# A change to a kernel

A Trainium2 kernel in raw Bass. Each change is traced through the code before it is run; then its result is given, and at the end why.

## The inputs

From the reference program:

~~~python
D_MODEL = 1024
BATCH = 1
SEQ = 1024
DEPTH = 2
GRID_W = 64
CTX_LEN = 256
CHUNK = 64
LN_EPS = 1e-5
GLA_WIDTH = D_MODEL // 2
GLA_HEADS = 4
GLA_DV = GLA_WIDTH // GLA_HEADS
GLA_DK = GLA_DV // 2
GLA_GATE_RANK = 16
GLA_GATE_NORM = 16.0
GLA_SIZES = (GLA_HEADS * GLA_DK, GLA_HEADS * GLA_DK, GLA_WIDTH, GLA_WIDTH, GLA_GATE_RANK, GLA_GATE_RANK)
GLA_COLS = sum(GLA_SIZES)
RWKV_WIDTH = D_MODEL // 2
RWKV_HEAD_DIM = 64
RWKV_HEADS = RWKV_WIDTH // RWKV_HEAD_DIM
RWKV_DECAY_RANK = 64
RWKV_ICLR_RANK = 64
RWKV_DECAY_SCALE = 0.6065306597
RWKV_GN_EPS = 64e-5
RWKV_SIZES = (RWKV_WIDTH, RWKV_WIDTH, RWKV_WIDTH, RWKV_WIDTH, RWKV_DECAY_RANK, RWKV_DECAY_RANK, RWKV_ICLR_RANK, RWKV_ICLR_RANK)
RWKV_COLS = sum(RWKV_SIZES)
EVEN_IN = GLA_COLS + RWKV_COLS
EVEN_OUT = GLA_WIDTH + RWKV_WIDTH
MLSTM_INNER = 2 * D_MODEL
MLSTM_HEADS = 4
MLSTM_DH = MLSTM_INNER // MLSTM_HEADS
QKV_BLOCK = 4
CONV_K = 3
kernel_name = 'hybrid_gla_rwkv7_mlstm_prefix_flow_block'
~~~

The reference program's inputs, by name, type and shape:

~~~text
x: float32 [1, 1024, 1024]
c: float32 [1, 1024]
ctx: float32 [1, 256, 1024]
c_ctx: float32 [1024]
mod_w: float32 [2, 1024, 3072]
mod_b: float32 [2, 3072]
ln_g: float32 [2, 1024]
ln_b: float32 [2, 1024]
e_w_in: float32 [1, 1024, 3872]
e_w_out: float32 [1, 1024, 1024]
gla_wa2_f: float32 [1, 16, 256]
gla_ba_f: float32 [1, 256]
gla_wa2_b: float32 [1, 16, 256]
gla_ba_b: float32 [1, 256]
gla_norm_g: float32 [1, 128]
rwkv_mu: float32 [1, 2304]
rwkv_w0_f: float32 [1, 512]
rwkv_ww2_f: float32 [1, 64, 512]
rwkv_w0_b: float32 [1, 512]
rwkv_ww2_b: float32 [1, 64, 512]
rwkv_a0_f: float32 [1, 512]
rwkv_wa2_f: float32 [1, 64, 512]
rwkv_a0_b: float32 [1, 512]
rwkv_wa2_b: float32 [1, 64, 512]
rwkv_k_k: float32 [1, 512]
rwkv_k_a: float32 [1, 512]
rwkv_r_k: float32 [1, 512]
rwkv_gn_g: float32 [1, 512]
rwkv_gn_b: float32 [1, 512]
o_w_in: float32 [1, 1024, 4096]
o_w_out: float32 [1, 2048, 1024]
ml_conv_w: float32 [1, 3, 3, 1, 2048]
ml_conv_b: float32 [1, 2048]
ml_wq: float32 [1, 512, 4, 4]
ml_wk: float32 [1, 512, 4, 4]
ml_wv: float32 [1, 512, 4, 4]
ml_wi_f: float32 [1, 6144, 4]
ml_bi_f: float32 [1, 4]
ml_wf_f: float32 [1, 6144, 4]
ml_bf_f: float32 [1, 4]
ml_wi_b: float32 [1, 6144, 4]
ml_bi_b: float32 [1, 4]
ml_wf_b: float32 [1, 6144, 4]
ml_bf_b: float32 [1, 4]
ml_norm_g: float32 [1, 2048]
ml_skip: float32 [1, 2048]
~~~

## The kernel

This version passes the check below. Parts that the changes do not touch are left out, as marked.

~~~python
from itertools import count as count_from
from contextlib import ExitStack, contextmanager
import numpy as np
import concourse.bass as bass
from concourse import mybir
F32 = mybir.dt.float32
F32R = mybir.dt.float32r
I32 = mybir.dt.int32
ALU = mybir.AluOpType
ACT = mybir.ActivationFunctionType
P = 128
D = 1024
CTX = 256
SEQ = 1024
T = CTX + SEQ
# ... lines 16 to 18 left out
CH = 128
NCH = T // CH
CTXCH = CTX // CH
# ... lines 22 to 33 left out
HEADS1 = 4
DH = 512
# ... lines 36 to 42 left out
    one = np.float32
# ... lines 44 to 60 left out
    at, n = {}, 0
    for k, v in constants().items():
        at[k] = (n, n + v.shape[1])
# ... lines 64 to 111 left out
GCOLS = 3 * D // GROUPS4
# ... lines 113 to 123 left out
        last = pe.transpose(G.PS[:, bank + i // 4, (i % 4) * P:(i % 4 + 1) * P], modrow[:, i * P:(i + 1) * P], G.c("ident"))
    return last
def mod_columns(dve, G, bank, layer):
    src = G.PS[:, bank:bank + 2, :].rearrange("p a b -> p (a b)")[:, 0:GCOLS].rearrange("p (i g r) -> p g i r", g=GROUPS4, r=32)
# ... lines 128 to 130 left out
    g, at, n, _ = GATE_PIECES[piece]
# ... lines 132 to 145 left out
def front_program(nc, A, G, xnat, hi, lo, w, wlr, win, modw, modb, modrow, gates_sb, full, rows, c_rows, cols1):
    PS = G.PS
# ... lines 148 to 153 left out
    sems = ("consts x_in c_in c_ps rows_in zeroed modb_in w0 w1 w2 w3 mod_k cols cols_sb cond_sb mod_ps mod_row vec_ps vec_sb gates_ps gate_row "
            "gate_ps gate_sb stored w_in small_in turned taken hi_ok lo_dve lo_pool")
    with phase(nc, sems) as (block, s):
# ... lines 157 to 195 left out
        def _(pe):
# ... lines 197 to 224 left out
            for n, (k, at, m) in enumerate(jobs):
# ... lines 226 to 230 left out
                if n == COLS_AT:
# ... lines 232 to 234 left out
                    for h in range(2):
                        turned = pe.transpose(PS[:, 0, P * (h + 1):P * (h + 1) + q], rows[0:q, 1 + h, :], G.c("ident")[0:q, 0:q])
# ... lines 237 to 320 left out
    PS = G.PS
# ... lines 322 to 365 left out
def project_split(pe, PS, bank, wh, wl, hh, hl, pieces, at=0):
# ... lines 367 to 373 left out
def flat(PS, bank, rows=P, n=T):
    return PS[0:rows, bank:bank + 3, :].rearrange("p a b -> p (a b)")[:, 0:n]
# ... lines 376 to 418 left out
def values_phase(nc, A, G, hi, lo, free, win, w, wh, wl, wvh, wvl, wlr):
# ... lines 420 to 423 left out
    PS = G.PS
    sems = ("w_in0 w_in1 first_hi first_lo hi_ok lo_pool lr_ps lg_ok m_in0 m_in1 mod_k zeroed modb_in mod_row vec_ps vec_sb gate_ps gate_sb "
            "v_ps v_sb v_out0 v_out1 small step")
    with phase(nc, sems) as (block, s):
        w_in, m_in, v_out = [s["w_in0"], s["w_in1"]], [s["m_in0"], s["m_in1"]], [s["v_out0"], s["v_out1"]]
        def part(q):
# ... lines 430 to 544 left out
def project_phase(nc, A, G, xnat, hi, lo, LW, LA):
    win = A.p["e_w_in"][0].rearrange("(k p) n -> p k n", p=P)
    with ExitStack() as ctx:
# ... lines 548 to 559 left out
        more = sb("pair_bufs", [P, 6, T])
        bufs = [free[:, (2 + i) * T:(3 + i) * T] for i in range(6)] + [more[:, i] for i in range(6)]
        sg, aa, rt, kt, (K, R, kk, khs) = bufs[0:2], bufs[2:4], bufs[4:6], bufs[6:8], bufs[8:12]
        wab = sb("w_pair_lr", [P, 2, P])
        PL = sb("PL", [P, 2, NCH])
        half, ka1 = sb("half", [P, 2]), sb("ka1", [P, 4])
        mus, keep = sb("mix_mus", [P, 18, 4]), sb("mix_keep", [P, 18])
        blk = sb("blocks_out", [P, NCH, 2, 32])
        PS = G.PS
# ... lines 569 to 585 left out
        last = len(TILES0) - 1
        sems = ("w_in0 w_in1 hi_ok lo_ok prod evicted mixed posted stored0 stored1 step consts lr_in k_in r_in v_in "
                "pp_ps by_act by_dve sq_ok c_ok ln_ok root e_ok pl_ok ready0 ready1 rk_ok kh_ok st0 st1 st_pl st_bonus pstep half_ok blk_st")
        with phase(nc, sems) as (block, s):
# ... lines 590 to 743 left out
            def _(act):
# ... lines 745 to 787 left out
                for n in range(last + 1):
# ... lines 789 to 793 left out
                    src = flat(PS, 3 * (n % 2))
# ... lines 795 to 836 left out
                        prep_step.add(dve.tensor_tensor_scan(o, G.c("ones"), x, 0.0, ALU.mult, ALU.add))
# ... lines 838 to 928 left out
def rwkv_units(nc, A, G):
    with ExitStack() as ctx:
# ... lines 931 to 936 left out
        G.cst_rwkv = sb("cst_rwkv", [P, G.ends[4] - G.ends[3]])
        U, Ut, tmp = sb("blocks", [P, 32, 32]), sb("blocks_t", [P, 32, 32]), sb("block_tmp", [P, 256])
        XQ, XE = sb("inv_first", [P, NCH, 64]), sb("inv_other", [P, NCH, 32])
# ... lines 940 to 947 left out
        PS = G.PS
        loads = " ".join(f"ld{c}" for c in range(NCH))
        sems = (loads + " consts once zero bx_ps bx_sb kx_ps kx_sb rk_sb nat_ps nat_sb z_ps z_sb rel_in inv_ok zt_ok zu_st zt_st x_in y32_ps y32_sb "
# ... lines 951 to 958 left out
        def part(c, at, d=0, n=P):
# ... lines 960 to 976 left out
        with phase(nc, sems) as (block, s):
# ... lines 978 to 1065 left out
            def _(pe):
# ... lines 1067 to 1111 left out
                def y32(n):
# ... lines 1113 to 1119 left out
                    for j in range(HC):
                        for h in range(2):
                            i = 2 * j + h
                            c = slots(n).start + j
                            for b in range(2):
                                for d in range(2):
                                    k1, k2 = PAIRED[d][b]
                                    first = XQ[block32(k1), i, 32 * (k1 % 2):32 * (k1 % 2) + 32] if b == d else XE[block32(k1), i]
                                    last = pe.matmul(PS[block32(k2), 0, 32 * i:32 * i + 32], N[block32(k1), 0, d, c, h, block32(k2)],
                                                     first, start=True, stop=True)
# ... lines 1130 to 1368 left out
                def root(p, i):
                    t, w = pieces(piece(p, i))
                    act.wait_ge(s["vr_ps"], 3 * p + i + 1)
                    act.activation(sq[:, t], PS[:, stat_bank(p, piece(p, i)), 0:w], ACT.Ln, scale=1.0 / 64, bias=eps[:]).then_inc(s["vr_sb"], 1)
                    if i == 2:
                        act.wait_ge(s["vr_sb"], 3 * (p + 1))
                        act.activation(sq[:], sq[:], ACT.Exp, scale=-0.5).then_inc(s["rt_ok"], 1)
# ... lines 1376 to 1577 left out
def gla_units(nc, A, G):
    with ExitStack() as ctx:
# ... lines 1580 to 1592 left out
        PS = G.PS
        TURNED = [(0, CTX), (CTX, T)]
        sems = ("zero bl_zero next_in third_bank s_zero eps_ok lgr_ok st_in0 st_in1 nat_in0 nat_in1 v_in0 v_in1 sg_in0 sg_in1 x_ps x_sb log_ok sum_ok a_ok turned begun ready scored merged "
# ... lines 1596 to 1617 left out
        SPANS = [(0, 8), (8, NCH)]
        SCORE_ORDER = [[8, 9, 0, 1, 2, 3, 4, 5, 6, 7], list(range(NCH))]
        def half(u):
# ... lines 1621 to 1625 left out
        def rows(d):
# ... lines 1627 to 1632 left out
        with phase(nc, sems) as (block, s):
# ... lines 1634 to 1686 left out
            def _(pe):
# ... lines 1688 to 1744 left out
                def turn(h):
                    pe.wait_ge(s["ready"], level_ready(h, NLEV))
                    pe.wait_ge(s["vr_sb"], 3 * (h + 1))
                    if h + 1 < GLA_HEADS:
                        pe.wait_ge(s["base_sb"], h + 2)
                    for j in range(3):
                        if j == 2:
                            pe.wait_ge(s["kn_sb"], 3 * h + 1)
                        for i, c in enumerate(chunks(j)):
                            last = pe.transpose(PS[:, prep_bank(j), i * P:(i + 1) * P], k[:, h % 2, c * CH:(c + 1) * CH], G.c("ident"))
                        last.then_inc(s["kn_ps"], 1)
# ... lines 1756 to 1797 left out
                def variance(h):
                    if h == GLA_HEADS - 1:
                        pe.wait_ge(s["ln_ok"], h)
                    for i in range(3):
                        t, m = piece(i)
                        pe.wait_ge(s["squared"], 3 * h + i + 1)
                        pe.matmul(PS[:, 3 + i, 0:m], G.c("ones"), sq[:, h % 2, t], start=True, stop=True).then_inc(s["var_ps"], 1)
# ... lines 1805 to 1837 left out
            def _(act):
                step = Steps(act, s["act_step"])
                def backward(h):
# ... lines 1841 to 1844 left out
                    for j, dst in enumerate((q, k)):
                        for lo, hi in TURNED:
                            act.activation(dst[rows(1), h % 2, lo:hi], nat[rows(1), h % 2, j, lo:hi][:, ::-1], ACT.Copy).then_inc(s["turned"], 1)
                def gate_in(h):
                    if h:
                        act.wait_ge(s["a_ok"], h)
# ... lines 1851 to 1857 left out
                def log_in(h):
                    act.activation(l[:], l[:], ACT.Ln, bias=G.c("ones")[:, 0:1]).then_inc(s["log_ok"], 1)
                def decays(h):
# ... lines 1861 to 1863 left out
                    act.activation(total(0), x[:], ACT.Exp, scale=1.0 / 16).then_inc(s["a_ok"], 1)
                def queries(h):
                    act.wait_ge(s["ready"], level_ready(h, NLEV))
                    if h == 0:
                        act.wait_ge(s["zero"], 4)
                    else:
                        act.wait_ge(s["o_ps"], 3 * h)
                    act.activation(qd[rows(0), 0], q[rows(0), h % 2], ACT.Copy).then_inc(s["qd_ok"], 1)
                    for lo, hi in TURNED:
                        act.activation(qd[rows(1), 1, lo:hi], q[rows(1), h % 2, lo:hi][:, ::-1], ACT.Copy).then_inc(s["qd_ok"], 1)
# ... lines 1874 to 1887 left out
                def blocks(h):
                    act.wait_ge(s["merged"], NF * (h + 1))
                    if h == 0:
                        act.wait_ge(s["zero"], 2)
# ... lines 1892 to 1899 left out
                def far(h):
                    act.wait_ge(s["scored"], level_scored(h, NF))
                    if h == 0:
                        act.wait_ge(s["zero"], 2)
# ... lines 1904 to 1921 left out
                def log_var(h):
                    act.wait_ge(s["var_ps"], 3 * h + 3)
                    act.activation(sq[:, h % 2], flat(PS, 3), ACT.Ln, scale=1.0 / P, bias=eps[:]).then_inc(s["ln_ok"], 1)
                def root(h):
                    act.wait_ge(s["ln_ok"], h + 1)
                    if h < GLA_HEADS - 1:
                        act.activation(sq[:, h % 2], sq[:, h % 2], ACT.Exp, scale=-0.5).then_inc(s["root"], 1)
                    else:
                        for i in range(3):
                            t, m = piece(i)
                            act.activation(sq[:, h % 2, t], sq[:, h % 2, t], ACT.Exp, scale=-0.5).then_inc(s["root"], 1)
# ... lines 1933 to 1974 left out
            def _(pool):
                pool.memset(AT[:, 0].rearrange("p d c t -> p (d c t)"), 0.0).then_inc(s["zero"], 1)
                pool.wait_ge(s["zero"], 1)
                pool.memset(AT[:, 1].rearrange("p d c t -> p (d c t)"), 0.0).then_inc(s["zero"], 1)
                pool.wait_ge(s["zero"], 2)
                pool.memset(qd[rows(1), 0], 0.0).then_inc(s["zero"], 1)
                pool.wait_ge(s["zero"], 3)
                pool.memset(qd[rows(0), 1], 0.0).then_inc(s["zero"], 1)
            @block.vector
            def _(dve):
# ... lines 1985 to 1989 left out
                def first(h):
                    dve.wait_ge(s["a_ok"], h + 1)
                    dve.wait_ge(s["turned"], 4 * (h + 1))
# ... lines 1993 to 2007 left out
                def merge(h, lv):
# ... lines 2009 to 2014 left out
                    dve.copy_predicated(BL[:, h % 2],
                                        G.c(f"parted{LEVELS[lv]}").bitcast(I32)[:, None, :].broadcast_to([P, 2 * NCH, BLK]),
                                        flat(PS, 0).rearrange("p (c t) -> p c t", t=BLK)).then_inc(s["merged"], 1)
# ... lines 2018 to 2074 left out
def out0_phase(nc, A, G, w_out, x_of, xnew, extra):
    with ExitStack() as ctx:
# ... lines 2077 to 2087 left out
        PS = G.PS
        def whole(buf, u):
            return buf[:, 2 * (u % 2):2 * (u % 2) + 2, :].rearrange("p a (k t) -> p (a k) t", t=P)
        sems = ("y_in0 y_in1 y_in2 y_in3 t_in0 t_in1 w_in0 w_in1 wh_ok wl_ok yh_ok yl_ok th_ok tl_ok row_in x_in0 x_in1 x_in2 used tile_used "
                "taken summed mean_ok root added stored step eps_ok extra_in")
        FIRST = 4
        with phase(nc, sems) as (block, s):
# ... lines 2095 to 2102 left out
            def _(sp):
# ... lines 2104 to 2122 left out
                for j in range(2, KT):
# ... lines 2124 to 2129 left out
                    if j == 3:
                        sp.dma_start(gate[:], A.gates_d[0:2].rearrange("g p n -> p g n")).then_inc(s["row_in"], 16)
                        for i, v in enumerate(("ln_g", "ln_b")):
                            sp.dma_start(ln[:, i], A.p[v][0:1, :].broadcast_to([P, D])).then_inc(s["row_in"], 16)
# ... lines 2134 to 2175 left out
            def _(dve):
                step = Steps(dve, s["step"])
                def take(n):
                    if n >= FIRST:
                        dve.wait_ge(s["tile_used"], n - FIRST + 1)
                        dve.wait_ge(s["added"], n - 3)
                    gt = gate[:, 1 if n < CTXCH else 0]
                    dve.tensor_tensor(r[:, n % 4], PS[:, 2 * (n % 4):2 * (n % 4) + 2, :].rearrange("p a b -> p (a b)"), gt,
                                      ALU.mult).then_inc(s["taken"], 1)
# ... lines 2185 to 2206 left out
                dve.wait_ge(s["row_in"], 48)
# ... lines 2208 to 2220 left out
                def root(n):
                    act.wait_ge(s["mean_ok"], n + 1)
                    if n >= 2:
                        act.wait_ge(s["added"], n - 1)
                    act.activation(rstd[:, n % 2, 0:1], mv[:, n % 2, 1:2], ACT.Sqrt, bias=eps[:]).then_inc(s["root"], 1)
# ... lines 2226 to 2253 left out
def out1_phase(nc, A, G, B, w_out, x_of, store):
    with ExitStack() as ctx:
# ... lines 2256 to 2269 left out
        PS = G.PS
# ... lines 2271 to 2275 left out
        def half(buf, u):
            a = 2 * ((u + 2) % 3)
            return buf[:, a:a + 2, :].rearrange("p a (k t) -> p (a k) t", t=P)
        sems = ("y_in0 y_in1 y_in2 y_in3 t_in0 t_in1 w_in0 w_in1 wh_ok wl_ok yh_ok yl_ok th_ok tl_ok row_in x_in0 x_in1 used half_used "
                "taken summed mean_ok root added stored0 stored1 stored2 step eps_ok")
        with phase(nc, sems) as (block, s):
# ... lines 2282 to 2290 left out
            def _(sp):
# ... lines 2292 to 2306 left out
                for k in range(2, NT1):
# ... lines 2308 to 2314 left out
                    if k == 6:
                        sp.dma_start(gate, A.gates_d[2]).then_inc(s["row_in"], 16)
                        for i, v in enumerate(("ln_g", "ln_b")):
                            sp.dma_start(ln[:, i], A.p[v][1:2, :].broadcast_to([P, D])).then_inc(s["row_in"], 16)
# ... lines 2319 to 2363 left out
            def _(dve):
                step = Steps(dve, s["step"])
                def take(n):
                    if n >= FIRST:
                        dve.wait_ge(s["half_used"], 2 * (n - FIRST + 1))
                    if n >= 3:
                        dve.wait_ge(stored[n % 3], 16 * (n // 3))
                    dve.tensor_tensor(r[:, n % 3], PS[:, 2 * (n % 4):2 * (n % 4) + 2, :].rearrange("p a b -> p (a b)"), gate,
                                      ALU.mult).then_inc(s["taken"], 1)
# ... lines 2373 to 2394 left out
                dve.wait_ge(s["row_in"], 48)
# ... lines 2396 to 2399 left out
            def _(act):
                def high(u):
                    act.wait_ge(t_in[u % 2], 16 * (u // 2 + 1))
                    slot_used(act, u)
                    act.activation(half(yh, u), raw_half(u), ACT.Copy).then_inc(s["th_ok"], 1)
                def root(n):
                    act.wait_ge(s["mean_ok"], n + 1)
                    if n >= 2:
                        act.wait_ge(s["added"], n - 1)
                    act.activation(rstd[:, n % 2, 0:1], mv[:, n % 2, 1:2], ACT.Sqrt, bias=eps[:]).then_inc(s["root"], 1)
# ... lines 2410 to 2435 left out
            def _(pool):
                for u in range(UNITS):
                    pool.wait_ge(s["th_ok"], u + 1)
                    slot_used(pool, u)
                    pool.tensor_tensor(half(yl, u), raw_half(u), half(yh, u).bitcast(F32), ALU.subtract).then_inc(s["tl_ok"], 1)
PADW = GRID_W + 2
QSCALE = float(DH) ** -0.5
def mlstm_inputs(nc, A, G, B):
    TILES = NT1
    with ExitStack() as ctx:
# ... lines 2446 to 2462 left out
        PS = G.PS
# ... lines 2464 to 2467 left out
        def high_part(eng, i, src=None):
            return eng.activation(wh[i][:], w[:, i] if src is None else src, ACT.Copy)
        def low_part(eng, i, src=None):
# ... lines 2471 to 2479 left out
        sems = ("zero w_in0 w_in1 hi_ok lo_ok bd_ok bdt_ps bdt_sb fold_ps fold_sb bqk_sb xm_ps xm_sb padded "
                "z_ps z_sb conv_ok xc_ok kh_ok kl_ok q_ps qh_ok ql_ok v_ps v_sb gate_ps gate_sb step z_st v_st0 v_st1 x_st0 x_st1 k_st q_st bias_in")
        with phase(nc, sems) as (block, s):
            w_in, v_st, x_st = [s["w_in0"], s["w_in1"]], [s["v_st0"], s["v_st1"]], [s["x_st0"], s["x_st1"]]
            @block.sync
            def _(sp):
                load_w(sp, 1, w_in[1])
                for t in range(TILES):
# ... lines 2488 to 2497 left out
                    sp.dma_start(B.xc_d[t], xc[:, t % 2, CTX:]).then_inc(x_st[t % 2], 16)
# ... lines 2499 to 2506 left out
                    if t == 0:
                        sp.wait_ge(s["zero"], 1)
# ... lines 2509 to 2518 left out
            def _(pe):
# ... lines 2520 to 2585 left out
                for g in range(GROUPS4):
                    rows = slice(32 * g, 32 * g + 32)
# ... lines 2588 to 2591 left out
            def _(act):
# ... lines 2593 to 2598 left out
                def x_out(t):
# ... lines 2600 to 2603 left out
                    else:
                        act.wait_ge(s["zero"], 1)
                    act.activation(padl[:, 1:ROWS + 1, 1:GRID_W + 1], flat(PS, 0)[:, CTX:].rearrange("p (r w) -> p r w", w=GRID_W), ACT.Copy)
                    act.activation(padc[:, 1:CTX + 1], flat(PS, 0)[:, 0:CTX], ACT.Copy).then_inc(s["padded"], 1)
                    if t >= 2:
                        act.wait_ge(s["gate_ps"], t - 1)
                    act.activation(xm[:, i], flat(PS, 0), ACT.Copy).then_inc(s["xm_sb"], 1)
                def turn(t):
                    act.wait_ge(s["bdt_ps"], t + 1)
                    act.activation(BDT.rearrange("p a b -> p (a b)"), PS[:, 7, 0:3 * P], ACT.Copy).then_inc(s["bdt_sb"], 1)
                turn(0)
                x_out(0)
                for t in range(TILES):
# ... lines 2617 to 2622 left out
                    act.activation(sz, flat(PS, 3)[:, 0:SEQ], ACT.Silu).then_inc(s["z_sb"], 1)
# ... lines 2624 to 2665 left out
            def _(dve):
# ... lines 2667 to 2689 left out
                dve.memset(padl[:].rearrange("p a b -> p (a b)"), 0.0).then_inc(s["zero"], 1)
                dve.wait_ge(s["zero"], 1)
# ... lines 2692 to 2723 left out
TQ = SEQ // P
# ... lines 2725 to 2727 left out
def mlstm_heads(nc, A, G, B):
# ... lines 2729 to 2731 left out
        both = [c, 0, 1]
# ... lines 2733 to 2750 left out
        return slot(1 - minor(c) if j in (0, 1, c) else (0 if j < c else 1), c, j) - merged_at(c)
    NG = NCH // 2
    AX = mybir.AxisListType.X
# ... lines 2754 to 2759 stand in the diff
            return ctx.enter_context(nc.sbuf_tensor(n, s, t))
        QH, QL = (sb(n, [P, 2, 4, PQ], F32R) for n in ("Q_hi", "Q_lo"))
        KH, KL = (sb(n, [P, 4, T], F32R) for n in ("K_hi", "K_lo"))
        vraw, sx = G.vraw, G.sx
        VH, VL = sb("V_hi", [P, NCH, 4 * P], F32R), sb("V_lo", [P, NCH, 4 * P], F32R)
        cols, floor = sb("head_cols", [P, 2, NCH, HEADS1, 2]), sb("floor", [P, 2, NCH, HEADS1])
        pcol = sb("head_params", [P, NT1, TILE_PARAMS])
        Mrow = sb("M_row", [P, 2, SEQ])
        sz = sb("sz_in", [P, 4, SEQ // 2])
# ... lines 2769 to 2771 left out
        sums, least = sb("weight_sums", [P, 2, 2, P]), sb("least", [P, 2, 2, P])
        dg = sb("diag_arg", [P, 2, 2, P])
        H = sb("H", [P, TQ, DH])
# ... lines 2775 to 2777 left out
        PS = G.PS
        def carve(t, pattern, i):
            return t[:].rearrange(pattern)[:, i * T:(i + 1) * T]
# ... lines 2781 to 2787 stand in the diff
            least_in = [s["least_in0"], s["least_in1"]]
            k_in, q_in = [s[f"k_in{g}"] for g in range(NG)], [s["q_in0"], s["q_in1"]]
            def low_values(eng, h):
                for kt in range(4):
                    q = slice(kt * P, kt * P + P)
                    eng.wait_ge(s["v_hi"], 4 * h + kt + 1)
                    eng.tensor_tensor(VL[:, :, q], vraw[:, kt], VH[:, :, q].bitcast(F32), ALU.subtract).then_inc(s["v_lo"], 1)
            def rows_in(eng, h):
                eng.dma_start(Mrow[:].rearrange("p d t -> p (d t)"),
                              B.M_d[h:h + 1].rearrange("o d t -> o (d t)").broadcast_to([P, 2 * SEQ])).then_inc(s["row_in"], 16)
            @block.sync
            def _(sp):
                def load_k(h, g):
# ... lines 2801 to 2803 left out
                    for dst, src in ((KH, B.kh_d), (KL, B.kl_d)):
                        sp.dma_start(dst[:, :, t].bitcast(F32), src[h * 4:h * 4 + 4, :, t].rearrange("k p t -> p k t")).then_inc(k_in[g], 16)
                def load_q(m):
# ... lines 2807 to 2809 left out
                    for dst, src in ((QH, B.qh_d), (QL, B.ql_d)):
                        sp.dma_start(dst[:, m % 2].bitcast(F32), src[h * 4:h * 4 + 4, :, i * PQ:i * PQ + PQ].rearrange("k p t -> p k t")).then_inc(q_in[m % 2], 16)
                def load_v(h):
                    for kt in range(4):
                        sp.dma_start(vraw[:, kt], B.v_d[h * 4 + kt]).then_inc(s["v_in"], 16)
# ... lines 2815 to 2822 left out
                def store(u):
                    sp.wait_ge(s["y_ok"], 4 * (u + 1))
                    sp.dma_start(half_rows(B.y_d, u), sx[:]).then_inc(s["stored"] if u + 1 < 2 * HEADS1 else G.y_last, 16)
                def load_next():
                    sp.wait_ge(s["v_lo"], 4 * HEADS1)
# ... lines 2828 to 2836 left out
                for g in range(EARLY, NG):
                    load_k(0, g)
                for d, rows in enumerate((gM[0:4], gl[64:68])):
# ... lines 2840 to 2853 stand in the diff
                    load_q(m + 2)
                    if h + 1 < HEADS1:
# ... lines 2856 to 2861 left out
                    if h + 1 < HEADS1:
# ... lines 2863 to 2870 left out
                store(2 * HEADS1 - 1)
                sp.wait_ge(s["next_in"], 32)
# ... lines 2873 to 2890 stand in the diff
                    for g in gs:
                        x = NG * m + g
# ... lines 2893 to 2898 left out
                        for jj in range(2):
                            j = 2 * g + jj
                            out = PS[:, 4 + x % 4, jj * PQ:jj * PQ + PQ]
                            for kt in range(4):
                                kh, kl = KH[:, kt, j * P:(j + 1) * P], KL[:, kt, j * P:(j + 1) * P]
                                pe.matmul(out, kh, QH[:, m % 2, kt], start=(kt == 0), stop=False)
# ... lines 2905 to 2910 stand in the diff
                    for kt in range(4):
                        for i in range(4):
                            last = pe.transpose(PS[:, 4 + kt, i * P:(i + 1) * P], H[:, 4 * half + i, kt * P:(kt + 1) * P], G.c("ident"))
                        last.then_inc(s["turned"], 1)
                def den_sums(n):
                    c = n % TQ + CTXCH
# ... lines 2917 to 2919 left out
                    pe.matmul(PS[:, 2 + n % 2, 0:2 * P], G.c("ones"), sums[:, n % 2].rearrange("p d t -> p (d t)"), start=True, stop=True)
                    pe.matmul(PS[:, 2 + n % 2, 2 * P:2 * P + 1], sums[:, n % 2, 1 - minor(c)], G.c("ones")[:, 0:1],
                              start=True, stop=True).then_inc(s["den_ps"], 1)
                def values(n):
                    h, i = n // TQ, n % TQ
                    c = i + CTXCH
                    pe.wait_ge(s["w_hi"], n + 1)
                    pe.wait_ge(s["w_lo"], n + 1)
                    if i == 0:
                        pe.wait_ge(s["v_hi"], 4 * (h + 1))
                        pe.wait_ge(s["v_lo"], 4 * (h + 1))
                    if n >= 2:
                        pe.wait_ge(s["h_ok"], n - 1)
                    for j in range(NCH):
                        wh, wl = (x[n % 2][:, merged_slot(c, j)] for x in (WH, WL))
                        out = PS[:, n % 2, :]
                        pe.matmul(out, wh, VH[:, j], start=(j == 0), stop=False)
                        pe.matmul(out, wh, VL[:, j], start=False, stop=False)
                        last = pe.matmul(out, wl, VH[:, j], start=False, stop=(j == NCH - 1))
# ... lines 2939 to 2947 stand in the diff
                    den_sums(2 * m + 1)
                    if m + 1 < PAIRS:
                        scores(m + 1, range(EARLY), turns)
                    values(2 * m)
                    if m + 1 < PAIRS:
                        scores(m + 1, range(EARLY, NG), turns)
                    values(2 * m + 1)
                    if i == 2:
                        turn(h, 0, m + 2)
                        turns += 1
# ... lines 2958 to 2974 stand in the diff
                    c = i + CTXCH
                    if n >= 3:
                        act.wait_ge(s["w_lo"], n - 2)
                    if i == 0:
                        act.wait_ge(s["row_in"], 16 * (h + 1))
                    act.wait_ge(s["diag_ok"], 2 * n + 2)
                    for d in range(2):
                        for j in uses(d, c):
                            arg = dg[:, n % 2, d] if j == c else Mrow[:, d, i * P:(i + 1) * P]
                            last = act.activation(W[:, n % 3, slot(d, c, j)], arg, ACT.Exp, bias=cols[:, d, j, h, 0:1], scale=-1.0)
# ... lines 2985 to 2990 stand in the diff
                    act.dma_start(least[:, n % 2], B.F_d[h:h + 1, :, i * P:(i + 1) * P].broadcast_to([P, 2, P])).then_inc(least_in[n % 2], 16)
                def high(n):
                    at = merged_at(n % TQ + CTXCH)
# ... lines 2994 to 2998 left out
                    if n + 2 < STEPS:
                        least_rows(n + 2)
                def evict(n):
                    h, i = n // TQ, n % TQ
                    act.wait_ge(s["av_ps"], n + 1)
                    if h and i % 4 == 0:
                        act.wait_ge(s["turned"], 8 * (h - 1) + i + 4)
                    act.activation(H[:, i], PS[:, n % 2, :], ACT.Copy).then_inc(s["h_ok"], 1)
                def values(h):
                    act.wait_ge(s["v_in"], 64 * (h + 1))
                    if h:
                        act.wait_ge(s["av_ps"], TQ * h)
                        act.wait_ge(s["v_lo"], 4 * h)
                    for kt in range(4):
                        act.activation(VH[:, :, kt * P:kt * P + P], vraw[:, kt], ACT.Copy).then_inc(s["v_hi"], 1)
                act.activation(rs[:, 0, 0:1], G.c("ones")[:, 0:1], ACT.Exp)
                act.wait_ge(s["x_ok"], 1)
                gstep.link(act.activation(gl, gx, ACT.Abs))
                gstep.link(act.activation(gl, gl, ACT.Exp, scale=-1.0))
                act.activation(gl, gl, ACT.Ln, bias=G.c("ones")[:, 0:1]).then_inc(s["l_ok"], 1)
                act.activation(rs[:, 0, 1:2], G.c("ones")[:, 0:1], ACT.Exp)
# ... lines 3020 to 3033 stand in the diff
                least_rows(0)
                least_rows(1)
                for n in range(STEPS):
                    h, i = n // TQ, n % TQ
                    if n + 2 < STEPS:
                        decay(n + 2)
                    if i == 0 and h:
# ... lines 3041 to 3058 stand in the diff
                low_values(pool, 0)
                for n in range(STEPS):
# ... lines 3061 to 3065 left out
                    at = merged_at(n % TQ + CTXCH)
                    pool.tensor_tensor(WL[n % 2][:], W[:, n % 3, at:at + NCH], WH[n % 2][:].bitcast(F32), ALU.subtract).then_inc(s["w_lo"], 1)
            @block.vector
            def _(dve):
                step = Steps(dve, s["step"])
                gstep = Steps(dve, s["gstep"])
                def gates():
# ... lines 3073 to 3079 left out
                    gstep.publish(dve.tensor_scalar(gx[back, T - LRT + CTX:], PS[back, 0, LRT - 1:CTX - 1:-1], bias[back], None, ALU.add), s["x_ok"], 1)
                    gstep.add(dve.memset(gF, 0.0))
                    gstep.link(dve.memset(eps[:], EPS_LN))
                    dve.wait_ge(s["l_ok"], 1)
                    dve.wait_ge(s["zero"], 1)
                    for d in range(2):
                        f = slice(64 * d + 32, 64 * d + 36)
                        gstep.add(dve.scalar_tensor_tensor(gm[64 * d:64 * d + 4], gx[f], 0.0, gl[f], ALU.min, ALU.subtract))
                    gstep.wait()
                    gstep.link(dve.tensor_tensor_scan(gF[both], G.c("ones")[both, 0:1].broadcast_to([68, T]), gm[both], 0.0, ALU.mult, ALU.add))
                    gstep.publish(dve.tensor_tensor(ga[both], gx[both], gF[both], ALU.subtract), s["a_ok"], 1)
                    gstep.publish(dve.tensor_tensor_scan(gM[both], ga[both], ga[both], -3e38, ALU.max, ALU.max), s["rows_ok"], 1)
                    gstep.publish(dve.tensor_copy(gl[64:68, CTX:], gM[64:68, BACK[1]]), s["rows_ok"], 2)
# ... lines 3093 to 3102 stand in the diff
                    if n >= 2:
                        dve.wait_ge(s["d_ok"], n - 1)
                    if i == 0:
                        dve.wait_ge(s["row_in"], 16 * (h + 1))
                    for d in range(2):
                        dve.tensor_tensor(dg[:, n % 2, d], Mrow[:, d, i * P:(i + 1) * P], G.c("neg")[:, d * P:(d + 1) * P],
                                          ALU.subtract).then_inc(s["diag_ok"], 1)
                def skip(u):
                    if u == 0:
                        dve.wait_ge(s["pcol_in"], 16)
                    dve.wait_ge(s["x_in"], 16 * (u + 1))
                    for kt in range(4):
                        dve.tensor_scalar(sx[:, kt], sx[:, kt], pcol[:, 4 * (u // 2) + kt, 11:12], None, ALU.mult).then_inc(s["skip_ok"], 1)
                def weigh(m, g, a):
# ... lines 3117 to 3120 left out
                    src = PS[:, 4 + x % 4, :].rearrange("p (j a t) -> p j a t", j=2, a=2)
# ... lines 3122 to 3142 left out
                def begin_sums(n):
# ... lines 3144 to 3150 left out
                    for d in range(2):
                        first = summed_early(d, c)[0]
# ... lines 3153 to 3174 left out
                def merge(n):
# ... lines 3176 to 3181 left out
                    if n == 0:
                        dve.wait_ge(s["floor_ok"], 1)
                    if h and i % 4 == 0:
                        dve.wait_ge(s["spread"], 2 * h + i // 4 - 1)
# ... lines 3186 to 3192 left out
                    part = w[:, span(b, c)]
                    step.link(dve.tensor_tensor(part, part, low[:, b][:, None, :].broadcast_to([P, part.shape[1], P]), ALU.mult))
                    mine, other = w[:, NCH * (1 - b):NCH * (1 - b) + 3], w[:, NCH * b:NCH * b + 3]
                    dve.tensor_tensor(mine, mine, other, ALU.add).then_inc(s["merged"], 1)
                def collect(n):
# ... lines 3198 to 3213 stand in the diff
                    dve.wait_ge(s["skip_ok"], 8 * h + 4 * half + 4)
                    for kt in range(4):
                        dve.wait_ge(s["turned"], 8 * h + 4 * half + kt + 1)
                        dve.scalar_tensor_tensor(sx[:, kt], PS[:, 4 + kt, :], pcol[:, 4 * h + kt, 10:11], sx[:, kt],
                                                 ALU.mult, ALU.add).then_inc(s["y_half"], 1)
                def finish(h, half):
                    dve.wait_ge(s["z_in"], 16 * (2 * h + half + 1))
                    for kt in range(4):
# ... lines 3222 to 3230 stand in the diff
                diag(3)
                for n in range(2):
                    begin_sums(n)
                for n in range(2):
                    end_sums(n)
                for m in range(PAIRS):
                    h, i = m // PAIRS1, m % PAIRS1
                    n0, n1 = 2 * m, 2 * m + 1
                    merge(n0)
                    if i == 0 and h:
# ... lines 3241 to 3246 stand in the diff
                    if m:
                        collect(n0 - 1)
# ... lines 3249 to 3257 stand in the diff
                    collect(n0)
                    for n in (n0 + 4, n1 + 4):
                        if n < STEPS:
# ... lines 3261 to 3263 left out
                    if i == 0 and h:
                        skip(2 * h - 1)
                    if m + 1 < PAIRS:
# ... lines 3267 to 3278 stand in the diff
def build(nc, inputs, out):
    A = Names()
    A.p = inputs
# ... lines 3282 to 3295 left out
    at, ends = const_layout()
    with ExitStack() as ctx:
        def sb(n, s):
            return ctx.enter_context(nc.sbuf_tensor(n, s, F32))
        G = Names()
        G.count = 0
        G.PS = ctx.enter_context(nc.psum_tensor("PS", [P, 8, 512], F32))
        G.ends = ends
        G.cst = sb("cst", [P, ends[0]])
# ... lines 3305 to 3315 left out
        G.c = const
        G.vc = sb("vc", [P, P])
        G.modc = sb("modc", [P, 2, 16, 2])
# ... lines 3319 to 3336 left out
        G.cst_late = sb("cst_late", [P, G.ends[1] - G.ends[0]])
        B.bias = sb("gate_bias", [P, 1])
        with ExitStack() as c1:
            B.gates = c1.enter_context(nc.sbuf_tensor("gates1", [P, LRT], F32))
            B.cols, B.wqkv, B.wg = (c1.enter_context(nc.sbuf_tensor(n, [P, NT1] + x, F32))
                                    for n, x in (("tile_cols", [TILE_PARAMS]), ("wqkv", [3, 4]), ("w_gates", [3, 4, 4])))
            def maps_in(eng, sem, part):
# ... lines 3344 to 3406 left out
~~~

## The check

Each version is built for the chip and then run in the instruction-level simulator with its race detector on. The run must end, and the outputs must be finite and agree with the reference within bounds. A version can fail by a data race, a semaphore race, a deadlock, NaN or inf, wrong values, a read of memory that it has not written, or a refusal by the build. The simulator fills memory that was never written with NaN and refuses most reads of bytes that still belong to an earlier tile.

## Change 1, to the kernel above

~~~diff
--- before.py
+++ after.py
@@ -2754,6 +2754,8 @@
     EARLY = 3
     CUT = 2 * EARLY
     STEPS, PAIRS = HEADS1 * TQ, HEADS1 * PAIRS1
+    LAST_SPAN = 2 * HEADS1
+    SPANS = [slice(4 * (k % 2), 4 * (k % 2) + 4) for k in range(LAST_SPAN - 1)] + [slice(4, 7), slice(7, 8)]
     BACK = [slice(CTX - 1, None, -1), slice(T - 1, CTX - 1, -1)]
     with ExitStack() as ctx:
         def sb(n, s, t=F32):
@@ -2781,7 +2783,7 @@
         gx, gl, gF = (carve(H, "p a b -> p (a b)", i) for i in range(3))
         ga, gM = (t[:].rearrange("p a b -> p (a b)")[:, 0:T] for t in (sx, sz))
         gm = carve(W, "p a b c -> p (a b c)", 0)
-        sems = ("zero x_ok l_ok a_ok ga_ok rows_ok gturned cols_ok m_st pcol_in floor_ok gstep gact_step "
+        sems = ("zero x_ok l_ok a_ok ga_ok rows_ok row_ps gturned cols_ok m_st pcol_in floor_ok gstep gact_step "
                 "f_ok f_st least_in0 least_in1 summed den_ps merged h_ok spread scaled row_in k_in0 k_in1 k_in2 k_in3 k_in4 q_in0 q_in1 v_in x_in z_in v_hi v_lo w_hi w_lo scored weighted early_done even_done d_ok diag_ok av_ps mean_ok root normed "
                 "turned skip_ok y_half y_ok step stored next_in")
         with phase(nc, sems) as (block, s):
@@ -2840,14 +2842,14 @@
                     sp.wait_ge(s["rows_ok"], d + 1)
                     sp.dma_start(B.M_d[:, d], rows[:, CTX:]).then_inc(s["m_st"], 16)
                 sp.wait_ge(s["m_st"], 32)
-                rows_in(sp, 0)
                 sp.wait_ge(s["f_ok"], 2)
                 for d in range(2):
                     sp.dma_start(B.F_d[:, d], gl[64 * d + 32:64 * d + 36, CTX:]).then_inc(s["f_st"], 16)
                 load_q(1)
                 sp.dma_start(pcol[:], A.cols1_d.rearrange("k p j -> p k j")).then_inc(s["pcol_in"], 16)
                 sp.wait_ge(s["rows_ok"], 3)
-                sp.wait_ge(s["gturned"], 1)
+                sp.wait_ge(s["gturned"], 2)
+                sp.wait_ge(s["row_ps"], 2)
                 load_skip(0)
                 for h in range(HEADS1):
                     m = PAIRS1 * h
@@ -2873,18 +2875,29 @@
                 sp.wait_ge(s["stored"], 32 * HEADS1 - 16)
             @block.tensor
             def _(pe):
-                def gate_columns():
-                    for j, (srcs, first) in enumerate((((ga[0:4], gx[64:68]), 0), ((gx[32:36], gx[96:100]), CTXCH))):
-                        if j == 0:
-                            pe.wait_ge(s["a_ok"], 1)
-                            pe.wait_ge(s["ga_ok"], 2)
-                        else:
-                            pe.wait_ge(s["rows_ok"], 3)
-                        for d, src in enumerate(srcs):
-                            p = 64 * d + 32 * j
-                            for c in range(first, NCH):
-                                last = pe.transpose(PS[:, 2 * j + d, 4 * c:4 * c + 4], src[:, c * CH:(c + 1) * CH], G.c("ident")[p:p + 4, p:p + 4])
+                def gate_columns(j):
+                    srcs, first = ((ga[0:4], gx[32:36])[j], (gx[64:68], gx[96:100])[j]), (0, CTXCH)[j]
+                    if j == 0:
+                        pe.wait_ge(s["a_ok"], 1)
+                        pe.wait_ge(s["ga_ok"], 2)
+                    else:
+                        pe.wait_ge(s["rows_ok"], 3)
+                        pe.wait_ge(s["cols_ok"], 1)
+                    for d, src in enumerate(srcs):
+                        p = 64 * d + 32 * j
+                        if 2 * j + d:
+                            pe.wait_ge(s["gturned"], 2 * j + d)
+                        for c in range(first, NCH):
+                            at = 4 * NCH * (2 * j + d) + 4 * c
+                            last = pe.transpose(PS[:, 7, at:at + 4], src[:, c * CH:(c + 1) * CH], G.c("ident")[p:p + 4, p:p + 4])
                         last.then_inc(s["gturned"], 1)
+                def first_rows():
+                    for d, rows in enumerate((gM[0:1], gl[64:65])):
+                        pe.wait_ge(s["rows_ok"], d + 1)
+                        for i in range(2):
+                            last = pe.matmul(PS[:, 2 * d + i, :], G.c("ones")[64 * d:64 * d + 1, 0:P],
+                                             rows[:, CTX + 512 * i:CTX + 512 * i + 512], start=True, stop=True)
+                        last.then_inc(s["row_ps"], 1)
                 def scores(m, gs, turns):
                     h = m // PAIRS1
                     pe.wait_ge(q_in[m % 2], 32 * (m // 2 + 1))
@@ -2905,6 +2918,14 @@
                                 pe.matmul(out, kh, QL[:, m % 2, kt], start=False, stop=False)
                                 last = pe.matmul(out, kl, QH[:, m % 2, kt], start=False, stop=(kt == 3))
                         last.then_inc(s["scored"], 1)
+                def last_turn():
+                    for a, b in ((0, 3), (3, 4)):
+                        pe.wait_ge(s["normed"], STEPS - 4 + b)
+                        for kt in range(4):
+                            for i in range(a, b):
+                                last = pe.transpose(PS[:, 4 + kt, i * P:(i + 1) * P], H[:, 4 + i, kt * P:(kt + 1) * P], G.c("ident"))
+                            if b == 4:
+                                last.then_inc(s["turned"], 1)
                 def turn(h, half, scored):
                     pe.wait_ge(s["weighted"], NG * scored)
                     pe.wait_ge(s["normed"], TQ * h + 4 * half + 4)
@@ -2939,9 +2960,12 @@
                     last.then_inc(s["av_ps"], 1)
                 turns = 0
                 scores(0, range(EARLY), turns)
-                gate_columns()
+                gate_columns(0)
+                first_rows()
+                gate_columns(1)
+                pe.wait_ge(s["cols_ok"], 2)
                 scores(0, range(EARLY, NG), turns)
-                pe.wait_ge(s["cols_ok"], 2)
+                pe.wait_ge(s["row_in"], 16)
                 for m in range(PAIRS):
                     h, i = m // PAIRS1, m % PAIRS1
                     den_sums(2 * m)
@@ -2958,17 +2982,17 @@
                     if i == 0 and h:
                         turn(h - 1, 1, m + 2)
                         turns += 1
-                turn(HEADS1 - 1, 1, PAIRS)
+                last_turn()
             @block.scalar
             def _(act):
                 gstep = Steps(act, s["gact_step"])
-                def root(h, half):
-                    act.wait_ge(s["spread"], 2 * h + half + 1)
-                    t = slice(4 * half, 4 * half + 4)
+                def root(k):
+                    act.wait_ge(s["spread"], k + 1)
+                    t = SPANS[k]
                     act.activation(rs[:, 0, t], mv[:, t, 1], ACT.Sqrt).then_inc(s["root"], 1)
-                def normalize(h, half):
-                    act.wait_ge(s["scaled"], 2 * h + half + 1)
-                    for i in range(4 * half, 4 * half + 4):
+                def normalize(k):
+                    act.wait_ge(s["scaled"], k + 1)
+                    for i in range(SPANS[k].start, SPANS[k].stop):
                         act.activation(H[:, i], H[:, i], ACT.Identity, scale=rs[:, 0, i:i + 1], bias=rs[:, 1, i:i + 1]).then_inc(s["normed"], 1)
                 def decay(n):
                     h, i = n // TQ, n % TQ
@@ -2985,6 +3009,8 @@
                     last.then_inc(s["d_ok"], 1)
                     if i == TQ - 1 and h + 1 < HEADS1:
                         act.wait_ge(s["d_ok"], n + 1)
+                        if h == 0:
+                            act.wait_ge(s["m_st"], 32)
                         rows_in(act, h + 1)
                 def least_rows(n):
                     h, i = n // TQ, n % TQ
@@ -3020,14 +3046,17 @@
                 act.wait_ge(s["a_ok"], 1)
                 for t, u in ((slice(0, CTX), BACK[0]), (slice(CTX, T), BACK[1])):
                     act.activation(gx[64:68, t], ga[64:68, u], ACT.Copy).then_inc(s["ga_ok"], 1)
+                for d in range(2):
+                    act.wait_ge(s["row_ps"], d + 1)
+                    act.activation(Mrow[:, d], flat(PS, 2 * d, P, SEQ), ACT.Copy).then_inc(s["row_in"], 8)
                 act.wait_ge(s["rows_ok"], 3)
                 for d in range(2):
                     q = slice(64 * d + 32, 64 * d + 36)
                     act.activation(gl[q, CTX:], gx[q, CTX:], ACT.Exp).then_inc(s["f_ok"], 1)
-                values(0)
                 act.wait_ge(s["cols_ok"], 1)
                 decay(0)
                 decay(1)
+                values(0)
                 act.wait_ge(s["cols_ok"], 2)
                 act.activation(floor[:, :, CTXCH:], cols[:, :, CTXCH:, :, 1], ACT.Exp).then_inc(s["floor_ok"], 1)
                 act.wait_ge(s["f_st"], 32)
@@ -3041,18 +3070,20 @@
                         values(h)
                     high(n)
                     if i == 5:
-                        normalize(h, 0)
+                        normalize(2 * h)
                     if i == 1 and h:
-                        normalize(h - 1, 1)
+                        normalize(2 * h - 1)
                     if n:
                         evict(n - 1)
                     if i == 4:
-                        root(h, 0)
+                        root(2 * h)
                     if i == 0 and h:
-                        root(h - 1, 1)
+                        root(2 * h - 1)
+                root(LAST_SPAN - 1)
+                normalize(LAST_SPAN - 1)
                 evict(STEPS - 1)
-                root(HEADS1 - 1, 1)
-                normalize(HEADS1 - 1, 1)
+                root(LAST_SPAN)
+                normalize(LAST_SPAN)
             @block.gpsimd
             def _(pool):
                 pool.memset(gm, 0.0).then_inc(s["zero"], 1)
@@ -3093,10 +3124,11 @@
                     gstep.add(dve.scalar_tensor_tensor(gx[32:36, CTX:], gF[0:4, CTX:], -1.0, gM[0:4, CTX:], ALU.mult, ALU.subtract))
                     gstep.publish(dve.scalar_tensor_tensor(gx[96:100, CTX:], gF[64:68, BACK[1]], -1.0, gM[64:68, BACK[1]], ALU.mult, ALU.subtract),
                                   s["rows_ok"], 3)
-                def gate_columns():
-                    for j, first in ((0, 0), (1, CTXCH)):
-                        dve.wait_ge(s["gturned"], j + 1)
-                        src = PS[:, 2 * j:2 * j + 2, 0:NCH * HEADS1].rearrange("p d (c h) -> p d c h", h=HEADS1)
+                def gate_columns(part):
+                    for j, first in (((0, 0), (1, CTXCH))[part],):
+                        dve.wait_ge(s["gturned"], 2 * j + 2)
+                        at = 2 * NCH * HEADS1 * j
+                        src = PS[:, 7, at:at + 2 * NCH * HEADS1].rearrange("p (d c h) -> p d c h", d=2, h=HEADS1)
                         dve.tensor_copy(cols[:, :, first:, :, j], src[:, :, first:]).then_inc(s["cols_ok"], 1)
                 def diag(n):
                     h, i = n // TQ, n % TQ
@@ -3198,16 +3230,16 @@
                     h, i = n // TQ, n % TQ
                     dve.wait_ge(s["h_ok"], n + 1)
                     step.link(dve.bn_stats(st[:, n % 2], H[:, i]))
-                    if i % 4 < 3:
+                    if i % 4 < 3 and n != STEPS - 2:
                         dve.bn_aggr(mv[:, i], st[:, n % 2]).then_inc(s["mean_ok"], 1)
                     else:
-                        t = slice(i - 3, i + 1)
+                        t = slice(i - 3, i + 1) if n < STEPS - 2 else SPANS[LAST_SPAN - (STEPS - 1 - n)]
                         step.publish(dve.bn_aggr(mv[:, i], st[:, n % 2]), s["mean_ok"], n + 1)
                         step.link(dve.scalar_tensor_tensor(den[:, t], den[:, t], EPS_LN, den[:, t], ALU.mult, ALU.mult))
                         dve.tensor_tensor(mv[:, t, 1], mv[:, t, 1], den[:, t], ALU.add).then_inc(s["spread"], 1)
-                def scales(h, half):
-                    t = slice(4 * half, 4 * half + 4)
-                    dve.wait_ge(s["root"], 2 * h + half + 1)
+                def scales(k):
+                    t = SPANS[k]
+                    dve.wait_ge(s["root"], k + 1)
                     step.link(dve.reciprocal(rs[:, 0, t], rs[:, 0, t]))
                     dve.scalar_tensor_tensor(rs[:, 1, t], mv[:, t, 0], -1.0, rs[:, 0, t], ALU.mult, ALU.mult).then_inc(s["scaled"], 1)
                 def take(h, half):
@@ -3222,9 +3254,10 @@
                         dve.wait_ge(s["y_half"], 8 * h + 4 * half + kt + 1)
                         dve.tensor_tensor(sx[:, kt], sx[:, kt], sz[:, kt], ALU.mult).then_inc(s["y_ok"], 1)
                 gates()
-                gate_columns()
+                gate_columns(0)
                 diag(0)
                 diag(1)
+                gate_columns(1)
                 weigh_groups(0, range(EARLY))
                 weigh_groups(0, range(EARLY, NG))
                 diag(2)
@@ -3241,6 +3274,8 @@
                         low_values(dve, h)
                     merge(n1)
                     if i == 3:
+                        if h + 1 == HEADS1:
+                            take(h, 0)
                         finish(h, 0)
                     if i == 1 and h:
                         finish(h - 1, 1)
@@ -3249,9 +3284,9 @@
                     if m + 1 < PAIRS:
                         weigh_groups(m + 1, range(EARLY))
                     if i == 2:
-                        scales(h, 0)
+                        scales(2 * h)
                     if i == 0 and h:
-                        scales(h - 1, 1)
+                        scales(2 * h - 1)
                     if m + 1 < PAIRS:
                         begin_sums(n0 + 2)
                         begin_sums(n1 + 2)
@@ -3267,12 +3302,13 @@
                         weigh_groups(m + 1, range(EARLY, NG))
                         end_sums(n0 + 2)
                         end_sums(n1 + 2)
-                    if i == 2:
+                    if i == 2 and h + 1 < HEADS1:
                         take(h, 0)
                     if i == 0 and h:
                         take(h - 1, 1)
+                scales(LAST_SPAN - 1)
                 collect(STEPS - 1)
-                scales(HEADS1 - 1, 1)
+                scales(LAST_SPAN)
                 skip(2 * HEADS1 - 1)
                 take(HEADS1 - 1, 1)
                 finish(HEADS1 - 1, 1)
~~~

### Trace

1. Hunks in order.
- H1: `LAST_SPAN` = 8, `SPANS` of 9 slices.
- H2: new semaphore `row_ps`.
- H3 (SP): `rows_in(sp, 0)` removed; `gturned` wait 1 becomes 2; new wait `row_ps` >= 2 before `load_skip(0)`.
- H4 (PE): `gate_columns(j)` writes bank 7, one `gturned` per (j, d); `first_rows` matmuls into banks 0..3.
- H5: `last_turn`, banks 4..7, `normed`, `turned`.
- H6: PE prologue reordered, wait `row_in` >= 16.
- H7: `last_turn()` replaces the last `turn`; `root(k)`, `normalize(k)`.
- H8: ACT waits `m_st` >= 32 before `rows_in(act, 1)`.
- H9: ACT copies PSUM into `Mrow`, `row_in` += 8 twice; `values(0)` moved after `decay(1)`.
- H10: ACT tail reordered.
- H11: DVE `gate_columns(part)` reads bank 7.
- H12: `collect`, `scales(k)`; H13: DVE prologue; H14 to H16: `take(3, 0)` moved, tail `scales`.

2. Sizes. NCH = 10, TQ = 8, STEPS = 32, NG = 5. The printed halves use i = 0..3, so PAIRS1 = 4 and PAIRS = 16. SPANS[0..6] alternate 0:4 and 4:8, SPANS[7] = 4:7, SPANS[8] = 7:8.

3. Bank 7 layout. `at = 4 * NCH * (2j + d) + 4c` gives bases 0, 40, 80, 120 and ends at 160, below 512. DVE reads `at = 80 j`, width 80, as (d c h) = 2 x 10 x 4, which matches. For j = 1 PE writes c = 2..9 and DVE copies `src[:, :, first:]`, only those columns.

4. Bank 7 conflicts. The source partitions p are 0, 64, 32, 96, which are different row tiles. The Trainium skill, "PSUM — Partial Sum Buffer", says writes from different row tiles into one bank need synchronisation in software. `pe.wait_ge(s["gturned"], 2 * j + d)` makes each group wait for the previous one to complete. DVE reads j = 0 after `gturned` >= 2, and PE writes j = 1 only after `cols_ok` >= 1. `scores(0, 0..2)` uses banks 4, 5, 6. x = 3 uses bank 7 and comes after `pe.wait_ge(s["cols_ok"], 2)`. Every pair is ordered.

5. `first_rows`. The operands are `ones[64d:64d+1, 0:128]` and `rows` on the same partition (0 or 64), K = 1, N = 512, fp32, one bank each. d = 0 and d = 1 use different banks. Columns 256..768 and 768..1280 were written by the scan (`rows_ok` 1) and by `tensor_copy(gl[64:68, CTX:] ...)` (`rows_ok` 2). DVE's read of bank 0 in `gates()` publishes `x_ok`, upstream of `rows_ok`, so the write to bank 0 follows it. The values are row 0 (head 0) broadcast, which equals `M_d[0]`.

6. ACT copies. `flat(PS, 0, P, 1024)` covers banks 0 and 1 after `row_ps` >= 1, while PE may write banks 2 and 3. The slice `bank:bank+3` is cut to 1024 columns, so bank 2 is not touched. For d = 1 it covers banks 2 and 3, not bank 4. PE reuses banks 0..3 in `den_sums` and `values` only after `row_in` >= 16.

7. `row_in` now takes compute increments and DMA increments. The Trainium skill, "DMA: Bandwidth & Descriptors", asks for a dedicated semaphore that is 0 at its first DMA use; here it is 16 at that point. The skill also lists 1 as the compute increment, and 8 is used. The counts are 8 + 8 = 16, then 32, 48, 64. Can the wait for 16 be met by the DMA instead? `rows_in(act, 1)` follows `act.wait_ge(d_ok, 8)`. `decay(0)` already waited `row_in` >= 16 on ACT, so both copies are complete. DVE's wait for 16 precedes `diag_ok`, which `decay` waits on. PE's wait for 16 is ordered through `w_lo` >= 5 in `decay(7)` if `weigh` of m >= 1 lies upstream, which needs `scores(1)`, issued after that wait; n = 4 belongs to pair 2, so it does. The counts are unambiguous; whether the builder refuses the increment of 8 or the mixed use is not shown.

8. Prologue deadlock. PE `gate_columns(0)` needs `ga_ok` 2, which ACT gives after `a_ok`. `first_rows` needs `rows_ok` from `gates()`. ACT's copies give `row_in` 16, and DVE `diag(0)` needs it after `gate_columns(0)`. PE j = 1 needs `cols_ok` 1 and `rows_ok` 3, both earlier on DVE. `decay(0)` and `decay(1)` need `diag_ok` 2 and 4, given before DVE `gate_columns(1)`. `values(0)` on ACT needs only `v_in`. No cycle appears.

9. Aliases. `ga` lies in `sx`, `gM` in `sz`, and `gx`, `gl` in H. `load_skip(0)` overwrites `sx` or `sz` (body left out). `ga[0:4]` is read by PE group (0,0) and `ga[64:68]` by ACT before `ga_ok`; `gturned` >= 2 covers both. `gM[0:1]` is read by `first_rows`, covered by `row_ps` >= 2. The `M_d` store is covered by `m_st` >= 32 on SP. H is first rewritten by `evict(0)` after `av_ps`, behind `cols_ok` 2, and the `f_st` wait stays. ACT writes `gl[32:36]` and `gl[96:100]` while PE read `gl[64:65]`, which are disjoint partitions. The removed DMA carried no wait of its own, and the `M_d` ordering for later heads is restored by H8.

10. Tail counts. `spread` fires at n%4 = 3 for n = 3..27 (7 times), then at n = 30 (8) and n = 31 (9). For n = 30, t = SPANS[7] = 4:7; for n = 31, t = SPANS[8] = 7:8. `root(7)` waits 8, `root(8)` waits 9, and `scales` and `scaled` match. `normed` is 28 after span 6, 31 after span 7 and 32 after span 8; `last_turn` waits 31, then 32. `mv[:, 4:6]` were written by earlier `collect` calls, and `step.publish(... mean_ok, 31)` counts 31 increments, which covers them. `den[:, 6]` comes from `merge(30)`, earlier on DVE.

11. Tail deadlock. ACT runs `high(31)`, `evict(30)`, `root(7)`, `normalize(7)`, `evict(31)`. DVE at m = 15 runs `merge(30)`, `merge(31)`, `take(3,0)`, `finish`, `collect(29)`, `collect(30)`, then `scales(7)` and `collect(31)`. `take(3,0)` needs `turned` 28 from `turn(3,0,16)`, issued after `values(29)`, with `normed` >= 28 from `normalize(6)` at n = 29. `values(29)` needs `high(29)`, which comes before that. `scales(6)` runs at m = 14. PE `den_sums(30)` and `den_sums(31)` follow that turn and feed `merge`, so `turned` is issued before `take`. Nothing waits backwards.

12. `last_turn` and the dropped `weighted` wait. Banks 4..7 were last read by `take(3,0)`. On DVE, `take(3,0)` now precedes `collect(30)`, and `finish(3,0)` waits `y_half` for all four reads. So `spread` 8, `root`, `scaled` and `normed` 31 follow their completion. `weighted` >= 80 was already waited in `turn(3, 0, 16)`. `turned` goes 29..32 on the last transpose per bank; the Trainium skill, "TensorE: Matmul & The Clock Gate", states that matmuls complete in program order. DVE reads bank 4+kt while PE writes only later banks. `normalize(7)` writes H[4..6] after their `bn_stats`, through `spread`. `evict(31)` writes H[7], and `skip_ok` for `take(3,0)` is unchanged.

13. Weighing. No certain fault is found. The residual risks are the mixed use of `row_in` with increments of 8, and the left-out lines of `scores` and `merge`. The riskiest new access is `last_turn` writing banks 4..7, closed by `finish(3,0)`'s `y_half` waits ahead of `normed` >= 31. The version is forecast to pass.

Verdict before the run: it passes the check (chance of passing: 66 in 100).

### Result

The version passed the check.

## Why change 1 passed

A near version failed with a data race:

~~~text
PsumBankConflict: PSUM bank conflict (core 0): PE WRITE(PS) and the earlier PE WRITE(PS) both use PSUM bank 7, partitions 0-31, and nothing orders them: the earlier instruction is PE instruction #11319 and engine PE is only synchronized with PE instructions through #11237. PSUM collision: two Tensor Engine matmuls from different row tiles (stationary operands at SBUF partitions 0 and 64, tiling mode 32x128) write the same PSUM bank quadrant (partitions 0-127 and 0-127) without ordering. The PE array runs different row tiles of one tiling mode concurrently; on trn2 this is NRT error 1004 (PSUM_COLLISION) at 4 or more fp32 columns per matmul and silently wrong sums at 1-2 columns.
[cut]
~~~

From that version to this one:

~~~diff
--- before.py
+++ after.py
@@ -2849,5 +2849,5 @@
                 sp.dma_start(pcol[:], A.cols1_d.rearrange("k p j -> p k j")).then_inc(s["pcol_in"], 16)
                 sp.wait_ge(s["rows_ok"], 3)
-                sp.wait_ge(s["gturned"], 1)
+                sp.wait_ge(s["gturned"], 2)
                 sp.wait_ge(s["row_ps"], 2)
                 load_skip(0)
@@ -2883,10 +2883,13 @@
                     else:
                         pe.wait_ge(s["rows_ok"], 3)
+                        pe.wait_ge(s["cols_ok"], 1)
                     for d, src in enumerate(srcs):
                         p = 64 * d + 32 * j
+                        if 2 * j + d:
+                            pe.wait_ge(s["gturned"], 2 * j + d)
                         for c in range(first, NCH):
                             at = 4 * NCH * (2 * j + d) + 4 * c
                             last = pe.transpose(PS[:, 7, at:at + 4], src[:, c * CH:(c + 1) * CH], G.c("ident")[p:p + 4, p:p + 4])
-                    last.then_inc(s["gturned"], 1)
+                        last.then_inc(s["gturned"], 1)
                 def first_rows():
                     for d, rows in enumerate((gM[0:1], gl[64:65])):
@@ -3122,7 +3125,7 @@
                     gstep.publish(dve.scalar_tensor_tensor(gx[96:100, CTX:], gF[64:68, BACK[1]], -1.0, gM[64:68, BACK[1]], ALU.mult, ALU.subtract),
                                   s["rows_ok"], 3)
-                def gate_columns():
-                    for j, first in ((0, 0), (1, CTXCH)):
-                        dve.wait_ge(s["gturned"], j + 1)
+                def gate_columns(part):
+                    for j, first in (((0, 0), (1, CTXCH))[part],):
+                        dve.wait_ge(s["gturned"], 2 * j + 2)
                         at = 2 * NCH * HEADS1 * j
                         src = PS[:, 7, at:at + 2 * NCH * HEADS1].rearrange("p (d c h) -> p d c h", d=2, h=HEADS1)
@@ -3252,7 +3255,8 @@
                         dve.tensor_tensor(sx[:, kt], sx[:, kt], sz[:, kt], ALU.mult).then_inc(s["y_ok"], 1)
                 gates()
-                gate_columns()
+                gate_columns(0)
                 diag(0)
                 diag(1)
+                gate_columns(1)
                 weigh_groups(0, range(EARLY))
                 weigh_groups(0, range(EARLY, NG))
~~~

The most fragile place is the new packing of all four gate-column groups into PSUM bank 7, at column bases 0, 40, 80 and 120. Their sources start at partitions `p = 64 * d + 32 * j`, that is 0, 64, 32 and 96, so they are different row tiles. Before the change each group had its own bank, `PS[:, 2 * j + d, ...]`, which kept them apart.

The message states the rule, and the near version's layout shows its reach: different row tiles of one tiling mode must not write one bank quadrant unordered, and disjoint columns do not help. The near version's message names operands at partitions 0 and 64 on bank 7, which matches d = 0 and d = 1 of j = 0, issued back to back. The passing version increments `gturned` once per group and adds `pe.wait_ge(s["gturned"], 2 * j + d)`, so each group waits for the previous one to complete.

The counts follow: DVE waits `2 * j + 2`, SP waits 2. `pe.wait_ge(s["cols_ok"], 1)` keeps the j = 1 writes off DVE's read of bank 7, and splitting `gate_columns(part)` only lets `diag(0)` and `diag(1)` run before DVE waits for `gturned` 4, since the unsplit loop also gave `cols_ok` 1 after its j = 0 copy. No run of a version lacking only that wait is shown. The simulator pass settles nothing about the chip.

The trace in hindsight. Step 4 decided it: it named the row tiles 0, 64, 32, 96 and the `gturned` wait whose absence the near version's conflict shows. Step 2 inferred PAIRS1 = 4 from the i = 0..3 branches. Step 5 rested on the left-out start of `gates()`, step 7 on the left-out bodies of `weigh` and the Pool loop, step 9 on the unseen `load_skip`, steps 10 and 11 on left-out lines of `merge` and `den_sums`. The result settles that the build and the race detector accept `row_in` with increments of 8 mixed with DMA increments; its behaviour on a chip is not run.

To carry over. When PE transposes or matmuls that had separate PSUM banks are packed into one bank, compare their operand start partitions: groups from different row tiles of one tiling mode that write the same bank quadrant need a completion wait or an explicit drain between them, even on disjoint columns. Then recount every wait on the semaphore whose increments multiplied.
